# A change to a kernel

A Trainium2 kernel in Tile. Each change is traced through the code before it is run; then its result is given, and at the end why.

## The inputs

From the reference program:

~~~python
D_MODEL = 1024
BATCH = 1
SEQ = 256
DEPTH = 1
CHUNK = 64
Q_BLOCK = 128
MEM_LEN = 256
MEM_HEADS = 4
MEM_DIM = D_MODEL // MEM_HEADS
FOX_DIM = 64
FOX_W = D_MODEL // 4
FOX_HEADS = FOX_W // FOX_DIM
DIFF_QK_DIM = 32
DIFF_V_DIM = 2 * DIFF_QK_DIM
DIFF_W = D_MODEL // 4
DIFF_HEADS = DIFF_W // DIFF_V_DIM
HGRN_DIM = 128
HGRN_W = D_MODEL - FOX_W - DIFF_W
HGRN_HEADS = HGRN_W // HGRN_DIM
MIX_W = FOX_W + DIFF_W + HGRN_W
IN_SIZES = (FOX_W, FOX_W, FOX_W, FOX_HEADS, DIFF_W, DIFF_W, DIFF_W, HGRN_W, HGRN_W, HGRN_W, HGRN_W)
IN_W = sum(IN_SIZES)
N_EXPERTS = 16
N_GROUPS = 4
EXPERTS_PER_GROUP = N_EXPERTS // N_GROUPS
TOP_K = 2
EXPERT_FF = D_MODEL // 2
ALPHA = (2 * DEPTH) ** 0.25
BETA = (8 * DEPTH) ** -0.25
LN_EPS = 1e-5
kernel_name = 'hybrid_fox_diff_hgrn2_moe_encoder'
_drawn_inputs = setup_inputs
def setup_inputs(seed: int = 0) -> dict:
    key = jax.random.key(seed)
    ks = jax.random.split(key, 26)
    f32 = jnp.float32
    def nrm(k, shape, scale):
        return jax.random.normal(k, shape, f32) * scale
    d = D_MODEL
    return {
        'x': nrm(ks[0], (BATCH, SEQ, d), 1.0),
        'mem': nrm(ks[1], (BATCH, MEM_LEN, d), 1.0),
        'ln_in_g': 1.0 + nrm(ks[2], (d,), 0.02),
        'ln_in_b': nrm(ks[3], (d,), 0.02),
        'w_in': nrm(ks[4], (DEPTH, d, IN_W), d ** -0.5),
        'fox_fb': jax.random.uniform(ks[5], (DEPTH, FOX_HEADS), f32, 1.0, 3.0),
        'lam_q1': nrm(ks[6], (DEPTH, DIFF_QK_DIM), 0.1),
        'lam_k1': nrm(ks[7], (DEPTH, DIFF_QK_DIM), 0.1),
        'lam_q2': nrm(ks[8], (DEPTH, DIFF_QK_DIM), 0.1),
        'lam_k2': nrm(ks[9], (DEPTH, DIFF_QK_DIM), 0.1),
        'diff_norm_g': 1.0 + nrm(ks[10], (DEPTH, DIFF_V_DIM), 0.02),
        'hgrn_lb': nrm(ks[11], (DEPTH, HGRN_W), 0.1),
        'hgrn_norm_g': 1.0 + nrm(ks[12], (DEPTH, HGRN_DIM), 0.02),
        'w_out': nrm(ks[13], (DEPTH, MIX_W, d), BETA * MIX_W ** -0.5),
        'mem_wq': nrm(ks[14], (DEPTH, d, d), d ** -0.5),
        'mem_wk': nrm(ks[15], (DEPTH, d, d), d ** -0.5),
        'mem_wv': nrm(ks[16], (DEPTH, d, d), d ** -0.5),
        'mem_wo': nrm(ks[17], (DEPTH, d, d), BETA * d ** -0.5),
        'router_w': nrm(ks[18], (d, N_EXPERTS), d ** -0.5),
        'router_b': nrm(ks[19], (N_EXPERTS,), 0.01),
        'w1': nrm(ks[20], (DEPTH, N_EXPERTS, d, EXPERT_FF), d ** -0.5),
        'w3': nrm(ks[21], (DEPTH, N_EXPERTS, d, EXPERT_FF), d ** -0.5),
        'w2': nrm(ks[22], (DEPTH, N_EXPERTS, EXPERT_FF, d), BETA * EXPERT_FF ** -0.5),
        'ln_g': 1.0 + nrm(ks[23], (DEPTH, 3, d), 0.02),
        'ln_b': nrm(ks[24], (DEPTH, 3, d), 0.02),
    }
def setup_inputs(seed=0):
    import zlib
    import numpy as np
    out = dict(_drawn_inputs(seed))
    spreads = {}
    factors = {'lam_q1': 2.692,
     'lam_k1': 2.687,
     'lam_k2': 8.0,
     'diff_norm_g': 3.487,
     'hgrn_norm_g': 3.507}
    for name, (base, spread) in spreads.items():
        noise = np.random.default_rng([zlib.crc32(name.encode()), seed]).standard_normal(out[name].shape)
        drawn = base * np.exp(spread * noise) if base else spread * noise
        out[name] = jnp.asarray(drawn.astype(out[name].dtype))
    for name, factor in factors.items():
        out[name] = (out[name] * factor).astype(out[name].dtype)
    return out
~~~

## The kernel

This version passes the check below. Parts that the changes do not touch are left out, as marked.

~~~python
import math
from contextlib import ExitStack
import concourse.bass as bass
import concourse.tile as tile
from concourse import mybir
from concourse.masks import make_identity
from concourse._compat import with_exitstack
F32 = mybir.dt.float32
F32R = mybir.dt.float32r
BF = mybir.dt.bfloat16
I32 = mybir.dt.int32
AF = mybir.ActivationFunctionType
OP = mybir.AluOpType
AX = mybir.AxisListType
PSUM = bass.MemoryType.PSUM
P = 128
T = 256
D = 1024
KT = 8
NE = 16
FF = 512
CAP = 64
ALPHA = 2.0 ** 0.25
IALPHA = 1.0 / ALPHA
EPS = 1e-5
LAM_INIT = 0.2
NEG = -1e30
SLOT = 8 * 260
@with_exitstack
def encoder_kernel(
# ... lines 31 to 33 left out
    diff_norm_g, hgrn_norm_g, w_out, mem_wq, mem_wk, mem_wv, mem_wo,
    router_w, router_b, w1, w3, w2, ln_g, ln_b,
    out,
    dbg=None,
):
    nc = tc.nc
    V, S, G, TE = nc.vector, nc.scalar, nc.gpsimd, nc.tensor
    def tap(name, ap):
        if dbg is not None and name in dbg:
            nc.sync.dma_start(dbg[name], ap)
    x, mem, w_in, w_out = x[0], mem[0], w_in[0], w_out[0]
    mem_wq, mem_wk, mem_wv, mem_wo = mem_wq[0], mem_wk[0], mem_wv[0], mem_wo[0]
# ... lines 46 to 49 left out
    const = ctx.enter_context(tc.tile_pool(name="const", bufs=1))
    small = ctx.enter_context(tc.tile_pool(name="small", bufs=6))
    keep = ctx.enter_context(tc.tile_pool(name="keep", bufs=1))
    ringa = ctx.enter_context(tc.tile_pool(name="ringa", bufs=1))
    ps_ctx = ExitStack()
    pp_ = ps_ctx.enter_context(tc.tile_pool(name="pp", bufs=1, space=PSUM))
    pools = [None]
    ws = ctx.enter_context(tc.tile_pool(name="ws", bufs=1))
    xa = ctx.enter_context(tc.tile_pool(name="xa", bufs=1))
    mix_ctx = ExitStack()
    mix = mix_ctx.enter_context(tc.tile_pool(name="mix", bufs=1, side="right"))
    NA, NB_, NC_ = 3, 7, 6
    cnt = [0]
    class Ring:
        def __init__(self, slots):
            self.slots, self.pos = slots, 0
        def next(self, n=SLOT):
            pool, tag, bufs = self.slots[self.pos % len(self.slots)]
            self.pos += 1
            cnt[0] += 1
            return pool.tile([P, n], F32, tag=tag, name=f"w_{cnt[0]}", bufs=bufs)
    class Slots:
        def __init__(self, pool, tag, n, shape, dt=F32):
            self.pool, self.shape, self.dt = pool, shape, dt
            self.free = [f"{tag}{i}" for i in range(n)]
            self.held = {}
        def get(self, name):
            if not self.free:
                return None
            tag = self.free.pop(0)
            cnt[0] += 1
            t = self.pool.tile(self.shape, self.dt, tag=tag, name=f"{name}_{cnt[0]}", bufs=1)
            self.held[id(t)] = (tag, t)
            return t
        def need(self, name):
            while True:
                t = self.get(name)
                if t is not None:
                    return t
                yield "wait"
        def put(self, t):
            self.free.append(self.held.pop(id(t))[0])
    b1 = Slots(pp_, "b1", 2, [P, 512])
    b2 = Slots(pp_, "b2", 2, [P, 1024])
# ... lines 94 to 96 left out
    def t8(tag, dt=F32):
        cnt[0] += 1
        return xa.tile([P, KT, T], dt, tag=f"t8{tag}", name=f"t8{tag}_{cnt[0]}", bufs=1)
    def sm(shape, name, dt=F32):
        cnt[0] += 1
        return small.tile(shape, dt, tag=f"sm_{'_'.join(map(str, shape))}_{dt}", name=f"{name}_{cnt[0]}")
    def ps1(name):
        cnt[0] += 1
        return pools[0].tile([P, 512], F32, tag="p1", name=f"{name}_{cnt[0]}")
    xz = keep.tile([P, 2, D], F32, tag="xz", name="xz")
    mt = t8("A").rearrange("p k t -> p (k t)").rearrange("p (b c) -> p b c", b=2)
    for tb in range(2):
        nc.sync.dma_start(mt[:, tb, :], mem[tb * P:(tb + 1) * P, :])
    rows0 = []
    for i, a in enumerate((ln_in_g, ln_in_b)):
        rows0.append(x4.get(f"row{i}"))
        S.dma_start(rows0[i][0:1, :], a.unsqueeze(0))
    def load_w(src, c0, n, parts=1):
        t = ring.next()
        tv = t[:, :KT * n].rearrange("p (k n) -> p k n", k=KT)
        sv = src[:, c0:c0 + n].rearrange("(k p) n -> p k n", p=P)
        for i in range(parts):
            k = slice(i * KT // parts, (i + 1) * KT // parts)
            nc.sync.dma_start(tv[:, k, :], sv[:, k, :])
        return t, n
    S.preload_act_table_set("natural_log_exp_and_others")
    ident = const.tile([P, P], F32, tag="ident", name="ident")
    make_identity(nc, ident)
    gb0 = ws.tile([P, 2, D], F32, tag="act", name="gb0", bufs=1)
    for i in range(2):
        G.partition_broadcast(gb0[:, i, :], rows0[i][0:1, :])
        x4.put(rows0[i])
    identb = const.tile([P, P], BF, tag="identb", name="identb")
    make_identity(nc, identb)
    epsc = const.tile([P, 2], F32, tag="epsc", name="epsc")
    G.memset(epsc[:, 0:1], EPS)
    G.memset(epsc[:, 1:2], EPS * IALPHA * IALPHA)
    rowU = mix.tile([P, 2, P], F32, tag="rowU", name="rowU")
    G.memset(rowU, 1.0)
    G.affine_select(out=rowU[:, 0, :], in_=rowU[:, 0, :], compare_op=OP.is_ge, fill=0.0,
                    base=0, pattern=[[1, P]], channel_multiplier=-1)
    rowG = mix.tile([P, 2, P], F32, tag="rowG", name="rowG")
    G.memset(rowG, 8.0)
    G.affine_select(out=rowG[:, 1, :], in_=rowG[:, 1, :], compare_op=OP.is_gt, fill=0.0,
                    base=0, pattern=[[-1, P]], channel_multiplier=1)
    foxm = mix.tile([P, 2, 2, P], BF, tag="foxm", name="foxm")
    G.memset(foxm, 0.0)
    for i in range(2):
        G.affine_select(out=foxm[:, i, 1, :], in_=foxm[:, i, 1, :], compare_op=OP.is_ge,
                        fill=NEG, base=0, pattern=[[-1, P]], channel_multiplier=1)
    dfm = mix.tile([P, 3, P], BF, tag="dfm", name="dfm")
# ... lines 148 to 150 left out
    LEVELS = [128, 64, 32, 16, 8, 4, 2]
    lmask = {}
    for B in LEVELS[2:]:
        h = B // 2
        m = mix.tile([P, P // B, h], BF, tag=f"lm{B}", name=f"lm{B}")
        G.memset(m, 1.0)
        G.affine_select(out=m, in_=m, compare_op=OP.is_ge, fill=0.0, base=0,
                        pattern=[[-B, P // B], [0, h]], channel_multiplier=1)
        G.affine_select(out=m, in_=m, compare_op=OP.is_ge, fill=0.0, base=h - 1,
                        pattern=[[B, P // B], [0, h]], channel_multiplier=-1)
        lmask[B] = m.rearrange("p a b -> p (a b)")
    ones_seg = mix.tile([P, 8, 64], BF, tag="ones_seg", name="ones_seg")
    G.memset(ones_seg, 1.0)
    G.memset(ones_seg[:, :, 0:1], 0.0)
    strict = const.tile([P, 2, P], BF, tag="strict", name="strict")
    G.memset(strict, 1.0)
    G.affine_select(out=strict[:, 0, :], in_=strict[:, 0, :], compare_op=OP.is_gt, fill=0.0,
                    base=0, pattern=[[1, P]], channel_multiplier=-1)
    iota1 = const.tile([P, CAP], F32, tag="iota1", name="iota1")
    G.iota(iota1, pattern=[[1, CAP]], base=1, channel_multiplier=0,
           allow_small_or_imprecise_dtypes=True)
    grp16 = const.tile([P, NE], F32, tag="grp16", name="grp16")
    G.iota(grp16, pattern=[[1, 4], [0, 4]], base=0, channel_multiplier=0,
           allow_small_or_imprecise_dtypes=True)
    iota16 = const.tile([P, NE], F32, tag="iota16", name="iota16")
    G.iota(iota16, pattern=[[1, NE]], base=0, channel_multiplier=0,
           allow_small_or_imprecise_dtypes=True)
    def load_gb(ln, t):
        gb = t.rearrange("p (a d) -> p a d", a=2)
        for i, a in enumerate((ln_g, ln_b)):
            nc.sync.dma_start(gb[:, i, :], a[0, ln:ln + 1, :].to_broadcast([P, D]))
        return gb
    def rsqrt(dst, v, eps_ap, eps, n, beside=None):
        l = sm([P, n], "rs_l")
        S.activation(l, v, AF.Ln, bias=eps_ap)
        S.activation(dst, l, AF.Exp, scale=-0.5)
        if beside:
            beside()
        a = sm([P, n], "rs_a")
        V.scalar_tensor_tensor(a, v, eps, dst, op0=OP.add, op1=OP.mult)
        V.tensor_mul(a, a, dst)
        V.tensor_scalar(a, a, -0.5, 1.5, op0=OP.mult, op1=OP.add)
        V.tensor_mul(dst, dst, a)
    def ln_rows(dst, z, st, gb, eps_i, eps, then=None):
# ... lines 195 to 197 left out
        def first(half):
            c = slice(512 * half, 512 * half + 512)
            zc = z[half] if isinstance(z, list) else z[:, c]
            V.scalar_tensor_tensor(dst[:, c], zc, mv[:, 0:1], gb[:, 0, c], op0=OP.subtract, op1=OP.mult)
        rsqrt(r, mv[:, 1:2], epsc[:, eps_i:eps_i + 1], eps, 1, lambda: first(0))
        for half in range(2):
            c = slice(512 * half, 512 * half + 512)
            if half:
                first(1)
            V.scalar_tensor_tensor(dst[:, c], dst[:, c], r, gb[:, 1, c], op0=OP.mult, op1=OP.add)
            if then is not None:
                then(c)
            yield
    def do_split(full, a):
        hi, lo = a
        S.copy(hi, full)
        V.tensor_sub(lo, full, hi.bitcast(F32))
    def to_T(src, tb, a=None, full=None):
        c0, c1 = tb * P, (tb + 1) * P
        pss = []
        for half in range(2):
            ps = ps1("tr") if pools[0] else (yield from b1.need("tr"))
            for k in range(4):
                kt = 4 * half + k
                TE.transpose(ps[:, k * P:(k + 1) * P], src[:, kt * P:(kt + 1) * P], ident)
            pss.append(ps)
        yield
        for half, ps in enumerate(pss):
            k0, k1 = half * 4, half * 4 + 4
            i = ps.rearrange("p (k t) -> p k t", k=4)
            if full is None:
                do_split(i, [q[:, k0:k1, c0:c1] for q in a])
            elif half == 0:
                S.copy(full[:, k0:k1, c0:c1], i)
            else:
                V.tensor_copy(full[:, k0:k1, c0:c1], i)
            if not pools[0]:
                b1.put(ps)
    def split_w(j, half):
        t, n = j.w
        if half == 0:
            cnt[0] += 1
            j.ws = tuple(ws.tile([P, SLOT], F32R, tag=tag, name=f"{tag}_{cnt[0]}", bufs=2) for tag in ("wh", "wl"))
        sl = slice(half * 4 * n, (half + 1) * 4 * n)
        S.copy(j.ws[0][:, sl], t[:, sl])
        eng = G if f"{j.key}.{half}" in POOL_HALVES else V
        eng.tensor_sub(j.ws[1][:, sl], t[:, sl], j.ws[0][:, sl].bitcast(F32))
    def parts(j):
        return tuple(a[:, :KT * j.n].rearrange("p (k n) -> p k n", k=KT) for a in j.ws)
    def proj_a(o, w, cb, a):
        wh, wl = w
        ah, al = a
        c = slice(cb * P, (cb + 1) * P)
        for kt in range(KT):
            TE.matmul(o, wh[:, kt, c], ah[:, kt, :], start=(kt == 0), stop=False)
            TE.matmul(o, wh[:, kt, c], al[:, kt, :], start=False, stop=False)
        for kt in range(KT):
            TE.matmul(o, wl[:, kt, c], ah[:, kt, :], start=False, stop=(kt == KT - 1))
    def proj_b(o, w, tb, a, part=range(KT), first=True, last=True):
        wh, wl = w
        ah, al = a
        c = slice(tb * P, (tb + 1) * P)
        for n, kt in enumerate(part):
            TE.matmul(o, ah[:, kt, c], wh[:, kt, :], start=(first and n == 0), stop=False)
            TE.matmul(o, al[:, kt, c], wh[:, kt, :], start=False, stop=False)
        for n, kt in enumerate(part):
            TE.matmul(o, ah[:, kt, c], wl[:, kt, :], start=False, stop=(last and n == len(part) - 1))
    LOGEXP, SILU = "natural_log_exp_and_others", "silu_and_others"
    def preload(name):
        x = S.preload_act_table_set(name)
        if pools[0]:
            tc.keep_in_program_order(x)
    class Halves:
        def __init__(self, lo, hi):
            self.t = lo, hi
        def __getitem__(self, i):
            p, k, c = i
            if isinstance(k, int):
                return self.t[k // 4][p, k % 4, c]
            return self.t[k.start // 4][p, slice(k.start % 4, k.stop - k.start // 4 * 4), c]
    def act(dt=F32R):
        cnt[0] += 1
        return ws.tile([P, KT, T], dt, tag="act", name=f"act_{cnt[0]}", bufs=1)
    def act4(dt=F32R):
        cnt[0] += 1
        return ws.tile([P, 4, T], dt, tag="act4", name=f"act4_{cnt[0]}", bufs=2)
    def act_pair():
        return act(), Halves(act4(), act4())
    class Job:
        def __init__(self, name, src, c0, n, half, after=None):
            self.name, self.src, self.c0, self.n, self.half, self.after = name, src, c0, n, half, after
    WAIT = "wait"
    jobs, done, active = [], set(), []
    n_load, n_split, n_run = [0], [0], [0]
    AHEAD = NA
    def loads_ahead(n):
        while n_load[0] < min(n, len(jobs)):
            j = jobs[n_load[0]]
            j.w = load_w(j.src, j.c0, j.n, parts=2 if n_load[0] == 0 else 1)
            n_load[0] += 1
    def splits_ahead(n):
        while n_split[0] < min(n, 2 * len(jobs)):
            split_w(jobs[n_split[0] // 2], n_split[0] % 2)
            n_split[0] += 1
    def start(*gens):
        active.extend(gens)
    def tick():
        todo = list(active)
        while todo:
            blocked, moved = [], False
            for g in todo:
                n = len(active)
                try:
                    if next(g) == WAIT:
                        blocked.append(g)
                    else:
                        moved = True
                except StopIteration:
                    active.remove(g)
                    moved = True
                    n -= 1
                blocked += active[n:]
            todo = blocked if moved else []
    def run_half(half, beside=tick, first=False):
        i = n_run[0]
        j = jobs[i]
# ... lines 324 to 330 left out
        if half:
            j.after(j)
            done.add(j.name)
            n_run[0] += 1
    def run(n=1, extra=None, first=False):
        for _ in range(n):
            for half in range(2):
                run_half(half, first=first)
            if extra:
                extra()
    def drain():
        while active:
            tick()
    def begin(g):
        next(g)
        start(g)
    def finish(g):
        for _ in g:
            pass
    def until(*names):
        while not all(n in done for n in names):
            yield WAIT
    def rows2(t):
        return t.rearrange("p k t -> p (k t)").rearrange("p (b c) -> p b c", b=2)
    def job_a(name, src, c0, a, evac):
        def half(j, cb):
            if cb == 0:
                j.ps = bj.get(name)
            proj_a(j.ps[:, cb * T:(cb + 1) * T], parts(j), cb, a)
        def after(j):
            evac(j.ps.rearrange("p (a t) -> p a t", a=2))
            bj.put(j.ps)
        jobs.append(Job(name, src, c0, 256, half, after))
    def job_b(name, src, c0, a, evac):
        def half(j, tb):
            if tb == 0:
                j.ps = bj.get(name)
            proj_b(j.ps[:, tb * 256:(tb + 1) * 256], parts(j), tb, a)
        def after(j):
            evac(j.ps.rearrange("p (a t) -> p a t", a=2))
            bj.put(j.ps)
        jobs.append(Job(name, src, c0, 256, half, after))
    def to(op, dst):
        return lambda ps: op(dst, ps)
    def silu(dst, src):
        S.activation(dst, src, AF.Silu)
# ... lines 377 to 379 left out
    hc = mix.tile([P, 4, T], F32, tag="hc", name="hc")
    fq = mix.tile([P, 2, T], F32, tag="fq", name="fq")
    fk = mix.tile([P, 2, T], F32, tag="fk", name="fk")
    fv = mix.tile([P, 2, 256], F32, tag="fv", name="fv")
    dq = mix.tile([P, 2, T], F32, tag="dq", name="dq")
    dk = mix.tile([P, 2, T], F32, tag="dk", name="dk")
    dv = mix.tile([P, 2, 256], F32, tag="dv", name="dv")
    lf = const.tile([P, 2, 4], F32, tag="lf", name="lf")
    h = keep.tile([P, 2, D], F32, tag="h", name="h")
    blk1 = mix.tile([P, P], F32, tag="blk1", name="blk1")
# ... lines 390 to 392 left out
    hold = {}
    def hq(): return hold["hq"]
    def hk(): return hold["hk"]
    def hv(): return rows2(hold["hvg"][:, 0:4, :])
    def hgs(): return rows2(hold["hvg"][:, 4:8, :])
    def bc(ap, n):
        return ap.to_broadcast(list(ap.shape[:-1]) + [n])
    def hf_chain(i, ps):
        t = yield from x4.need("hfe")
# ... lines 402 to 405 left out
        S.activation(e, psv, AF.Abs)
        S.activation(e, e, AF.Exp, scale=-1.0)
        S.activation(e, e, AF.Ln, bias=1.0)
        yield
        V.scalar_tensor_tensor(l, psv, 0.0, e, op0=OP.min, op1=OP.subtract)
        V.scalar_tensor_tensor(k, psv, -1.0, l, op0=OP.mult, op1=OP.add)
        b1.put(ps)
        S.activation(k, k, AF.Exp)
        V.tensor_tensor_scan(hc[:, 2 * i:2 * i + 2, :].rearrange("p a t -> p (a t)"),
                             ones_seg.rearrange("p a b -> p (a b)"),
                             l.rearrange("p a t -> p (a t)"), 0.0, op0=OP.mult, op1=OP.add)
        x4.put(t)
        done.add(f"hc{i}")
    def job_hf(i):
        def half(j, cb):
            if cb == 0:
                j.ps = b1.get("hf")
            proj_a(j.ps[:, cb * T:(cb + 1) * T], parts(j), cb, hT)
        def after(j):
            if i == 0:
                preload(LOGEXP)
            start(hf_chain(i, j.ps))
        jobs.append(Job(f"hf{i}", w_in, 2052 + 256 * i, 256, half, after))
    def job_fv():
        def half(j, tb):
            ps = bj.get("fv")
            proj_b(ps[:, :260], parts(j), tb, hT)
            j.pss = ([] if tb == 0 else j.pss) + [ps]
        def after(j):
            for tb, ps in enumerate(j.pss):
                V.tensor_add(lf[:, tb, :], ps[:, 256:260], fb)
                V.tensor_copy(fv[:, tb, :], ps[:, :256])
                bj.put(ps)
            fe = sm([P, 2, 4], "fe")
            S.activation(fe, lf, AF.Abs)
            S.activation(fe, fe, AF.Exp, scale=-1.0)
            S.activation(fe, fe, AF.Ln, bias=1.0)
            V.scalar_tensor_tensor(lf, lf, 0.0, fe, op0=OP.min, op1=OP.subtract)
        jobs.append(Job("fv", w_in, 512, 260, half, after))
    def job_hi(i):
        job_b(f"hi{i}", w_in, 2564 + 256 * i, hT,
              lambda ps: V.tensor_copy(hv()[:, :, 256 * i:256 * i + 256], ps))
    def job_hg(i):
        def half(j, tb):
            if tb == 0:
                j.ps = bj.get("hg")
            proj_b(j.ps[:, tb * 256:(tb + 1) * 256], parts(j), tb, hT)
        jobs.append(Job(f"hg{i}", w_in, 3076 + 256 * i, 256, half, lambda j: begin(hg_chain(i, j.ps))))
    def hg_chain(i, ps):
        e = hgs()[:, :, 256 * i:256 * i + 256]
        psv = ps.rearrange("p (a t) -> p a t", a=2)
        S.activation(e, psv, AF.Abs)
        S.activation(e, e, AF.Exp, scale=-1.0)
        S.activation(e, e, AF.Ln, bias=1.0)
        yield
        V.scalar_tensor_tensor(e, psv, 0.0, e, op0=OP.min, op1=OP.subtract)
        S.activation(e, e, AF.Exp)
        yield
        V.tensor_mul(e, e, psv)
        bj.put(ps)
    def job_hq(i):
        job_a(f"hq{i}", w_in, 1540 + 256 * i, hT, lambda ps: silu(hq()[:, 2 * i:2 * i + 2, :], ps))
    def job_mv(i):
        def evac(ps):
            if "mv" not in hold:
                hold["mv"] = rows2(t8("A"))
            V.tensor_copy(hold["mv"][:, :, 256 * i:256 * i + 256], ps)
        job_b(f"mv{i}", mem_wv, 256 * i, memT, evac)
    def job_mk(i):
        job_a(f"mk{i}", mem_wk, 256 * i, memT, to(S.copy, kT[:, 2 * i:2 * i + 2, :]))
    def job_mq(i):
        def evac(ps):
            if "qT" not in hold:
                hold["qT"] = t8("B")
            S.copy(hold["qT"][:, 2 * i:2 * i + 2, :], ps)
        job_a(f"mq{i}", mem_wq, 256 * i, h1T, evac)
    sts = {}
    def res_mm(ln, j, i, tb, a):
        proj_b(j.ps[:, :256], parts(j), tb, a)
    def res_out(ln, j, i, tb, ps=None):
        c = slice(256 * i, 256 * i + 256)
        if (ln, tb) not in sts:
            sts[ln, tb] = const.tile([P, 4, 6], F32, tag=f"st{ln}{tb}", name=f"st{ln}{tb}")
        V.scalar_tensor_tensor(xz[:, tb, c], j.ps[:, :256] if ps is None else ps, IALPHA, h[:, tb, c],
                               op0=OP.mult, op1=OP.add)
        V.bn_stats(sts[ln, tb][:, i, :], xz[:, tb, c])
    def job_res(ln, wsrc, i, a):
        def half(j, tb):
            if tb == 1:
                res_out(ln, j, i, 0)
                bj.put(j.ps)
            j.ps = bj.get(f"z{i}")
            res_mm(ln, j, i, tb, a)
        def after(j):
            res_out(ln, j, i, 1)
            bj.put(j.ps)
        jobs.append(Job(f"z{ln}{i}", wsrc, 256 * i, 256, half, after))
    yTs, h1T, at = [], [], []
    ORDER = ("mk0 mk1 mk2 hq0 hq1 hf0 hf1 dq dk dv fv fq fk hg0 hi0 hg1 hi1 mk3 mv0 "
# ... lines 505 to 507 left out
    for name in ORDER:
        if name == "fv":
            job_fv()
        elif name in ("dq", "dk", "fq", "fk"):
            c0 = {"dq": 772, "dk": 1028, "fq": 0, "fk": 256}[name]
            job_a(name, w_in, c0, hT, to(S.copy, {"dq": dq, "dk": dk, "fq": fq, "fk": fk}[name]))
        elif name == "dv":
            job_b(name, w_in, 1284, hT, to(V.tensor_copy, dv))
        else:
            makers[name[:2]](int(name[2]))
        jobs[-1].key = name
    POOL_HALVES = "mo2.1 mo3.1".split()
    loads_ahead(1)
    nc.sync.dma_start(xz[:, 0, :], x[0:P, :])
    loads_ahead(2)
    nc.sync.dma_start(xz[:, 1, :], x[P:2 * P, :])
    rw = const.tile([P, KT, NE], F32, tag="rw", name="rw")
    rb = const.tile([P, NE], F32, tag="rb", name="rb")
    fb = const.tile([P, 4], F32, tag="fb", name="fb")
    vc = const.tile([P, 2], F32, tag="vc", name="vc")
    lamv = const.tile([P, 4, 32], F32, tag="lamv", name="lamv")
    def small_loads():
        nc.sync.dma_start(fb, fox_fb.to_broadcast([P, 4]))
        for i, a in enumerate((lam_q1, lam_k1, lam_q2, lam_k2)):
            nc.sync.dma_start(lamv[:, i, :], a.to_broadcast([P, 32]))
        nc.sync.dma_start(vc[:, 0:1], hgrn_norm_g.rearrange("o p -> p o"))
        for i in range(2):
            nc.sync.dma_start(vc[64 * i:64 * i + 64, 1:2], diff_norm_g.rearrange("o p -> p o"))
        nc.sync.dma_start(rw, router_w.rearrange("(k p) e -> p k e", p=P))
        nc.sync.dma_start(rb, router_b.unsqueeze(0).to_broadcast([P, NE]))
    for tb in range(2):
        finish(to_T(mt[:, tb, :], tb, memT))
    def ln_in_chain(tb):
        st = sm([P, 2, 6], "st")
        for c in range(2):
            V.bn_stats(st[:, c, :], xz[:, tb, c * 512:(c + 1) * 512])
        yield
        yield from ln_rows(h[:, tb, :], xz[:, tb, :], st, gb0, 0, EPS)
        yield from to_T(h[:, tb, :], tb, hT)
# ... lines 547 to 555 left out
    A = hA[:, :1024].rearrange("p (n t) -> p n t", n=8)
    A01 = hA[:, 1024:1536].rearrange("p (n t) -> p n t", n=4)
    G.memset(hA[:, :1024], 0.0)
    def apply_level(sp, B):
        hB = B // 2
        o = hA[:, :1024].rearrange("p (n b x) -> p n b x", n=8, x=B)[:, :, :, hB:]
        i = sp.rearrange("p (n b x) -> p n b x", n=8, x=hB)
        if B >= 64:
            for b in range(P // B):
                r = slice(b * B, b * B + hB)
                V.tensor_copy(o[r, :, b, :], i[r, :, b, :])
        else:
            m = lmask[B].bitcast(mybir.dt.int16).unsqueeze(1).to_broadcast([P, 8, 64])
            V.copy_predicated(o, m.rearrange("p n (b x) -> p n b x", x=hB), i)
    def level_chain(B):
        X = yield from x4.need(f"X{B}")
# ... lines 572 to 618 left out
    def diag_chain():
        sp = yield from b2.need("Sd")
        kf, qf = (a.rearrange("p a t -> p (a t)") for a in (hk(), hq()))
        for n in range(8):
            c = slice(n * P, (n + 1) * P)
            TE.matmul(sp[:, c], kf[:, c], qf[:, c], start=True, stop=True)
        yield
        V.copy_predicated(A, identb.bitcast(mybir.dt.int16).unsqueeze(1).to_broadcast([P, 8, P]),
                          sp.rearrange("p (n t) -> p n t", n=8))
        b2.put(sp)
        levels_left.discard(0)
# ... lines 630 to 641 left out
        for tb in range(2):
# ... lines 643 to 653 left out
        S.activation(sq, po, AF.Square, scale=math.sqrt(1.0 / 128))
# ... lines 655 to 670 left out
        for tb in range(2):
# ... lines 672 to 677 left out
    def y_ready():
        yield from until("hq0", "hq1", "hg0", "hg1", "hf0", "hf1", "hi0", "hi1", "dq", "dk", "dv", "fq", "fk", "fv")
        if not yTs:
            yTs.extend((t8("B", F32R), t8("C", F32R)))
    def softmax_rows(ps_view, dst_view, nh, scale, name):
        mx = sm([P, nh], name + "mx")
        V.reduce_max(mx, ps_view, axis=AX.X)
        nm = sm([P, nh], name + "nm")
        V.tensor_scalar_mul(nm, mx, -scale)
        se = sm([P, nh], name + "se")
        for i in range(nh):
            S.activation(dst_view[:, i], ps_view[:, i], AF.Exp, scale=scale,
                         bias=nm[:, i:i + 1], accum_out=se[:, i:i + 1])
        return se
    def fox_chain():
        yield from until("fv", "fq", "fk")
        L = mix.tile([P, 4, 3, P], F32, tag="w6", name="L", bufs=1)
# ... lines 695 to 699 left out
        fP = mix.tile([P, 1536], F32, tag="fP", name="fP", bufs=1)
        pvs = []
        for tb in range(2):
# ... lines 703 to 748 left out
        PT = mix.tile([P, 1536], F32, tag="w6", name="PT", bufs=1)
        PT0 = PT[:, :1024].rearrange("p (h t) -> p h t", h=4)
        PT1 = PT[:, 1024:1536].rearrange("p (h t) -> p h t", h=4)
        for tb, sb in ((0, 0), (1, 0), (1, 1)):
# ... lines 753 to 764 left out
        for pr in range(2):
# ... lines 766 to 775 left out
    DSC = 32 ** -0.5
    dst = {}
    def diff_prep():
        dg8 = const.tile([P, 1], F32, tag="dg8", name="dg8")
        V.tensor_scalar_mul(dg8, vc[:, 1:2], 1.0 - LAM_INIT)
        V.tensor_mul(lamv[:, 0, :], lamv[:, 0, :], lamv[:, 1, :])
        V.tensor_mul(lamv[:, 1, :], lamv[:, 2, :], lamv[:, 3, :])
        ls = sm([P, 2], "ls")
        V.reduce_sum(ls, lamv[:, 0:2, :], axis=AX.X)
        S.activation(ls, ls, AF.Exp)
        lam = const.tile([P, 1], F32, tag="lam", name="lam")
        V.scalar_tensor_tensor(lam, ls[:, 0:1], LAM_INIT, ls[:, 1:2], op0=OP.add, op1=OP.subtract)
        dst["lam"], dst["g"] = lam, dg8
# ... lines 789 to 810 left out
        for tb in range(2):
# ... lines 812 to 814 left out
        for tb in range(2):
# ... lines 816 to 822 left out
        for tb in range(2):
            V.tensor_scalar(e[:, 1, cs[tb]], e[:, 1, cs[tb]], se[:, 1, tb:tb + 1], None, op0=OP.mult)
        for tb in range(2):
# ... lines 826 to 839 left out
        rows = slice(64 * hj, 64 * hj + 64)
# ... lines 841 to 864 left out
        S.activation(rs, rs, AF.Exp, scale=-0.5)
# ... lines 866 to 875 left out
    def diffs():
        yield from until("dq", "dk")
        diff_prep()
        for hd in range(4):
            start(diff_chain(hd))
            yield
            yield
# ... lines 883 to 887 left out
    rb_pool = ctx.enter_context(tc.tile_pool(name="ringb", bufs=1, side="right"))
    ering = Ring([(rb_pool, f"wb{i}", 1) for i in range(NB_ - 1)])
    gb1 = load_gb(0, rb_pool.tile([P, 2048], F32, tag=f"wb{NB_ - 1}", name="gb1", bufs=1))
    def load_chunk(e, i, r=None):
        tv = (r or ering).next(2048).rearrange("p (k n) -> p k n", k=4)
        if i < 4:
            src = (w1, w3)[i // 2][e, 512 * (i % 2):512 * (i % 2) + 512, :]
        else:
            src = w2[e, :, 512 * (i - 4):512 * (i - 4) + 512]
        nc.sync.dma_start(tv, src.rearrange("(k p) n -> p k n", p=P))
        return tv
    echunks = []
    for pr in range(NE // 2):
# ... lines 901 to 904 left out
    def expert_chunks(n):
        for _ in range(min(n, len(echunks) - n_chunk[0])):
            e, i = echunks[n_chunk[0]]
            experts[e // 2][e % 2][i] = load_chunk(e, i)
            n_chunk[0] += 1
    def expert_ahead(pr):
        expert_chunks(12 * (pr + 1) - n_chunk[0])
    EPSA = EPS * IALPHA * IALPHA
    LEAD = 8
    WARM = (4, 2, 2, 2, 6)
    def run_to(name, extra=None):
        while n_run[0] < len(ORDER) and ORDER[n_run[0]] != name:
            run(extra=extra)
    one_chunk = lambda: expert_chunks(1) if n_chunk[0] < NB_ - 1 else None
    def ln1_chain(tb):
        yield from ln_rows(h[:, tb, :], xz[:, tb, :], sts[0, tb], gb1, 1, EPSA)
        yield from to_T(h[:, tb, :], tb, h1T)
# ... lines 922 to 931 left out
        for tb in range(2):
# ... lines 933 to 967 left out
    def go(*heads):
        for hd in heads:
            next(mem[hd], None)
# ... lines 971 to 989 left out
    def part(n, hd):
        for tb in range(2):
            proj_b(js[n].ps[:, tb * 256:(tb + 1) * 256], parts(js[n]), tb, at, range(2 * hd, 2 * hd + 2),
                   hd == 0 and tb == 0, hd == 3 and tb == 1)
    go(0, 3, 1, 3)
    part(0, 0)
# ... lines 996 to 1005 left out
    finish(mem[3])
    ering.slots += [(xa, f"t8{t}", 1) for t in "FB"]
    expert_chunks(NB_ + 4 - n_chunk[0])
    splits_ahead(2 * i + 6)
    for tb in range(2):
# ... lines 1011 to 1014 left out
    for tb in range(2):
# ... lines 1016 to 1024 left out
    scores = const.tile([P, 2, NE], F32, tag="scores", name="scores")
    selb = const.tile([P, 2, NE], BF, tag="selb", name="selb")
    gate = const.tile([P, 2, NE], F32, tag="gate", name="gate")
    pos = const.tile([P, 2, NE], F32, tag="pos", name="pos")
    pgT = const.tile([P, 2, P], F32R, tag="pgT", name="pgT")
    poh = const.tile([P, 2, 2 * P], F32R, tag="poh", name="poh")
    gs8 = const.tile([P, 2, 8], F32, tag="gs8", name="gs8")
    V.memset(gs8, NEG)
    pp = pp_.tile([P, 1024], F32, tag="b20", name="pos", bufs=1)
    lgs = [pp_.tile([P, 1024], F32, tag="b21", name="lg", bufs=1)]
    def logits(tb, kts):
        lg = lgs[tb][:, :NE]
        for kt in kts:
            TE.matmul(lg, h2T[:, kt, tb * P:(tb + 1) * P], rw[:, kt, :], start=(kt == 0), stop=(kt == KT - 1))
    def route(tb):
        z = sm([P, NE], "z")
        S.activation(z, lgs[tb][:, :NE], AF.Exp, scale=-1.0)
        yield
        V.tensor_scalar_add(z, z, 1.0)
# ... lines 1044 to 1058 left out
        def top(src, n):
            m8 = sm([P, 8], "m8")
            i8 = sm([P, 8], "i8", mybir.dt.uint32)
            f8 = sm([P, 8], "f8")
            V.max(m8, src)
            yield
            V.max_index(i8, m8, src)
            yield
            V.tensor_copy(f8[:, 0:n], i8[:, 0:n])
            yield
            return f8
        f8 = yield from top(gs8[:, tb, :], 1)
        pen = sm([P, NE], "pen")
        V.tensor_scalar(pen, grp16, f8[:, 0:1], NEG, op0=OP.not_equal, op1=OP.mult)
        yield
        V.tensor_add(pen, pen, bf)
# ... lines 1075 to 1079 left out
        V.scalar_tensor_tensor(se, iota16, f8[:, 1:2], se, op0=OP.is_equal, op1=OP.add)
        o = pp[:, tb * NE:(tb + 1) * NE]
        if tb == 0:
            TE.matmul(o, strict[:, 0, :], selb[:, 0, :], start=True, stop=True)
        else:
            TE.matmul(o, strict[:, 1, :], selb[:, 0, :], start=True, stop=False)
            TE.matmul(o, strict[:, 0, :], selb[:, 1, :], start=False, stop=True)
        yield
        V.scalar_tensor_tensor(pos[:, tb, :], o, 1.0, selb[:, tb, :], op0=OP.add, op1=OP.mult)
        yield
    def gates(tb):
        oh = sm([P, NE], "oh")
        V.tensor_mul(oh, selb[:, tb, :], scores[:, tb, :])
        gsum = sm([P, 1], "gsum")
        V.reduce_sum(gsum, oh, axis=AX.X)
        V.reciprocal(gsum, gsum)
        V.tensor_scalar(gate[:, tb, :], oh, gsum, IALPHA, op0=OP.mult, op1=OP.mult)
    h2p = [None, None]
    def gather_mm(q, tb, xgs):
        V.tensor_tensor(poh[:, tb].rearrange("p (e c) -> p e c", e=4),
                        iota1.unsqueeze(1).to_broadcast([P, 4, CAP]),
                        bc(pos[:, tb, 4 * q:4 * q + 4].unsqueeze(2), CAP), op=OP.is_equal)
        for kt in range(KT):
            for i in range(2):
                TE.matmul(xgs[kt // 2][:, kt % 2 * 256:(kt % 2 + 1) * 256], h2p[i][:, tb, kt * P:(kt + 1) * P],
                          poh[:, tb], start=(tb == 0 and kt % 2 == 0 and i == 0),
                          stop=(tb == 1 and kt % 2 == 1 and i == 1))
    def tr_half(tb, half):
        ps = b1.get("tr")
        for k in range(4):
            kt = 4 * half + k
            TE.transpose(ps[:, k * P:(k + 1) * P], h[:, tb, kt * P:(kt + 1) * P], ident)
        S.copy(h2T[:, 4 * half:4 * half + 4, tb * P:(tb + 1) * P], ps.rearrange("p (k t) -> p k t", k=4))
        b1.put(ps)
    def warm(n):
        for _ in range(n):
            TE.matmul(wm[:, :P], ident, ident, start=True, stop=True)
    def z_mm(n, tb):
        j = js[n]
        j.ps = (bj if tb else b1).get("z")
        res_mm(1, j, 2 + n, tb, at)
    def z_out(n, tb):
        res_out(1, js[n], 2 + n, tb)
        (bj if tb else b1).put(js[n].ps)
    z_mm(0, 0)
    z_out(0, 0)
# ... lines 1126 to 1132 left out
    z_mm(1, 1)
    ering.slots += ring.slots + [(ws, "wl", 2)] * 2
    expert_chunks(NA + 2)
    ering.slots += [(xa, "t8A", 1), (xa, "t8C", 1)]
    tr_half(0, 0)
    tr_half(0, 1)
    logits(0, range(KT))
    z_out(1, 1)
    wm = bj.get("wm")
    lgs.append(bj.get("lg"))
    warm(WARM[0])
    r0, r1 = route(0), route(1)
# ... lines 1145 to 1147 left out
    h2p[0] = ws.tile([P, 2, D], F32R, tag="act", name="h2hi", bufs=1)
# ... lines 1149 to 1158 left out
    h2p[1] = keep.tile([P, 2, D], F32R, tag="xz", name="h2lo")
    G.tensor_sub(h2p[1][:, 0, :], h[:, 0, :], h2p[0][:, 0, :].bitcast(F32))
    for _ in range(LEAD):
# ... lines 1162 to 1165 left out
    for _ in r0:
# ... lines 1167 to 1173 left out
    for tb in range(2):
# ... lines 1175 to 1178 left out
    xg4 = ws.tile([P, KT, 2 * P], F32, tag="wh", name="xg4", bufs=2)
    def gather_out(xgs):
        for i in range(4):
            (S.copy, V.tensor_copy)[i % 2](xg4[:, 2 * i:2 * i + 2, :], xgs[i].rearrange("p (k t) -> p k t", k=2))
    gather_out(xgs0)
    pc = pp[:, 2 * NE:3 * NE]
    TE.matmul(pc, strict[:, 1, :], selb[:, 0, :], start=True, stop=False)
    TE.matmul(pc, strict[:, 1, :], selb[:, 1, :], start=False, stop=True)
    cmax = sm([P, 1], "cmax")
    V.reduce_max(cmax, pc, axis=AX.X)
    cmaxi = const.tile([P, 1], I32, tag="cmaxi", name="cmaxi")
    V.tensor_copy(cmaxi, cmax)
    preload(SILU)
    expert_chunks(2)
    man_ctx.close()
    ps_ctx.close()
    pools[0] = ctx.enter_context(tc.tile_pool(name="p8", bufs=8, space=PSUM, reuse_waits="tile"))
    yhl = ws.tile([P, 2, 512], F32R, tag="act4", name="yhl", bufs=2)
    pk = ws.tile([P, 4, 256], F32, tag="act4", name="pk", bufs=2)
    ering.slots.append((ws, "wh", 2))
    gsl = const.tile([P, NE // 2], F32, tag="gsl", name="gsl")
    def gather(q):
        xgs = [ps1("xg") for _ in range(4)]
        for tb in range(2):
            gather_mm(q, tb, xgs)
        gather_out(xgs)
    def by_slots(pr):
        gt = ps1("gt")
        p = poh[:, :, pr % 2 * P:(pr % 2 + 1) * P].bitcast(F32)
        for tb in range(2):
            TE.transpose(gt[:, tb * P:(tb + 1) * P], p[:, tb], ident)
        for tb in range(2):
            TE.matmul(gt[:, 2 * P:2 * P + 2], p[:, tb], gate[:, tb, 2 * pr:2 * pr + 2], start=(tb == 0), stop=(tb == 1))
        V.tensor_copy(pgT, gt[:, :2 * P].rearrange("p (b t) -> p b t", b=2))
        for ee in range(2):
            r = slice(64 * ee, 64 * ee + 64)
            V.tensor_copy(gsl[r, pr:pr + 1], gt[r, 2 * P + ee:2 * P + ee + 1])
    def stage1(pr, ee, we):
        hp = []
        for wi in range(2):
            hps = ps1(f"h{wi}")
            for kt in range(KT):
                for half in range(2):
                    TE.matmul(hps[64 * half:64 * half + 64, :256], xg4[:, kt, (2 * (pr % 2) + ee) * CAP:(2 * (pr % 2) + ee + 1) * CAP],
                              we[2 * wi + kt // 4][:, kt % 4, half * 256:half * 256 + 256],
                              start=(kt == 0), stop=(kt == KT - 1))
            hp.append(hps)
        hid = pk[:, ee]
        S.activation(hid, hp[0][:, :256], AF.Silu)
        V.tensor_mul(hid, hid, hp[1][:, :256])
    def hid_T(ee):
        hid = pk[:, ee]
        hps = ps1("hidT")
        for c in range(2):
            TE.transpose(hps[:, c * P:(c + 1) * P], hid[:, c * P:(c + 1) * P], ident)
        hidT = pk[:, 2 + ee].rearrange("p (c f s) -> p c f s", c=2, f=2)
        S.copy(hidT, hps[:, :2 * P].rearrange("p (c f s) -> p c f s", c=2, f=2))
        return hidT
    def stage2(pr, hidTs, wss, cps):
        for half in range(2):
            c = slice(half * 512, half * 512 + 512)
            yp = ps1("y")
            for kt in range(4):
                for ee in range(2):
                    TE.matmul(yp[64 * ee:64 * ee + 64, :], hidTs[ee][:, kt % 2, kt // 2, :],
                              wss[ee][4 + half][:, kt, :], start=(kt == 0), stop=(kt == 3))
            S.activation(yhl[:, 0], yp, AF.Copy, scale=gsl[:, pr:pr + 1])
            V.scalar_tensor_tensor(yhl[:, 1], yp, gsl[:, pr:pr + 1], yhl[:, 0].bitcast(F32),
                                   op0=OP.mult, op1=OP.subtract)
            for tb in range(2):
                cp = ps1("cp") if cps is None else cps[tb][half]
                for i in range(2):
                    TE.matmul(cp, pgT[:, tb, :], yhl[:, i], start=(cps is None and i == 0), stop=(i == 1))
                if cps is None:
                    V.tensor_add(h[:, tb, c], cp, h[:, tb, c])
    def overflow(slots):
        hx, hid2 = (slots[i][0].tile([P, 2048], F32, tag=slots[i][1], name=f"ov{i}", bufs=slots[i][2])
                    for i in range(2))
        hx = hx.rearrange("p (k t) -> p k t", k=KT)
        hid2 = hid2.rearrange("p (a b c) -> p a b c", a=2, b=2)
        wr = Ring(slots[2:])
        for tb in range(2):
            finish(to_T(h2p[0][:, tb, :].bitcast(F32), tb, full=hx))
            for half in range(2):
                ps = ps1("otr")
                for k in range(4):
                    kt = 4 * half + k
                    TE.transpose(ps[:, k * P:(k + 1) * P], h2p[1][:, tb, kt * P:(kt + 1) * P].bitcast(F32), ident)
                o = hx[:, 4 * half:4 * half + 4, tb * P:(tb + 1) * P]
                V.tensor_add(o, o, ps.rearrange("p (k t) -> p k t", k=4))
        go = scores
        V.tensor_scalar(go, pos, float(CAP), None, op0=OP.is_gt)
        V.tensor_mul(go, go, gate)
        for e in range(NE):
            for wi in range(2):
                we = [load_chunk(e, 2 * wi + i, wr) for i in range(2)]
                for tb in range(2):
                    hps = ps1(f"oh{wi}")
                    for kt in range(KT):
                        TE.matmul(hps, hx[:, kt, tb * P:(tb + 1) * P], we[kt // 4][:, kt % 4, :],
                                  start=(kt == 0), stop=(kt == KT - 1))
                    if wi == 0:
                        S.activation(hid2[:, 0, tb], hps, AF.Silu)
                    else:
                        V.tensor_mul(hid2[:, 0, tb], hid2[:, 0, tb], hps)
            for tb in range(2):
                tp = ps1("ohT")
                for c in range(4):
                    TE.transpose(tp[:, c * P:(c + 1) * P], hid2[:, 0, tb, c * P:(c + 1) * P], ident)
                V.tensor_copy(hid2[:, 1, tb], tp)
            we = [load_chunk(e, 4 + i, wr) for i in range(2)]
            for tb in range(2):
                for half in range(2):
                    c = slice(half * 512, half * 512 + 512)
                    yp = ps1("oy")
                    for kt in range(4):
                        TE.matmul(yp, hid2[:, 1, tb, kt * P:(kt + 1) * P], we[half][:, kt, :],
                                  start=(kt == 0), stop=(kt == 3))
                    V.scalar_tensor_tensor(h[:, tb, c], yp, go[:, tb, e:e + 1], h[:, tb, c],
                                           op0=OP.mult, op1=OP.add)
    LAST = NE // 2 - 1
    rv = nc.values_load(cmaxi[0:1, 0:1], min_val=0, max_val=T)
    for pr in range(NE // 2):
        expert_ahead(pr + 1)
        if pr == LAST:
            n = len(ering.slots)
            rest = [ering.slots[(ering.pos + i) % n] for i in range(n - 12)]
            gb3, rows = (rest[i][0].tile([P, 2048], F32, tag=rest[i][1], name=f"gb3{i}", bufs=rest[i][2])
                         for i in range(2))
            gb3 = gb3.rearrange("p (a d) -> p a d", a=2)
            for i, a in enumerate((ln_g, ln_b)):
                nc.sync.dma_start(rows[0:1, i * D:(i + 1) * D], a[0, 2:3, :])
                G.partition_broadcast(gb3[:, i, :], rows[0:1, i * D:(i + 1) * D])
            with tc.If(rv > CAP):
                overflow(rest[1:])
        wss = experts[pr]
        stage1(pr, 0, wss[0])
        by_slots(pr)
        stage1(pr, 1, wss[1])
        hidTs = [hid_T(0)]
        if pr % 2 and pr < LAST:
            gather(pr // 2 + 1)
        hidTs.append(hid_T(1))
        cps = None
        if pr == LAST:
            preload(LOGEXP)
            cps = [[ps1("cp"), ps1("cp")] for _ in range(2)]
            for tb in range(2):
                for half in range(2):
                    TE.matmul(cps[tb][half], ident, h[:, tb, half * 512:half * 512 + 512],
                              start=True, stop=False)
        stage2(pr, hidTs, wss, cps)
    for tb in range(2):
        st = sm([P, 2, 6], "st")
        for half in range(2):
            V.bn_stats(st[:, half, :], cps[tb][half])
        finish(ln_rows(h[:, tb, :], cps[tb], st, gb3, 1, EPSA,
                       lambda c: nc.sync.dma_start(out[tb * P:(tb + 1) * P, c], h[:, tb, c])))
_INS = ['x', 'mem', 'ln_in_g', 'ln_in_b', 'w_in', 'fox_fb', 'lam_q1', 'lam_k1', 'lam_q2', 'lam_k2',
        'diff_norm_g', 'hgrn_norm_g', 'w_out', 'mem_wq', 'mem_wk', 'mem_wv', 'mem_wo',
        'router_w', 'router_b', 'w1', 'w3', 'w2', 'ln_g', 'ln_b']
_OUTS = [((1, 256, 1024), 'float32')]
def kernel(**inputs):
    import numpy as _np
    import concourse.bacc as _bacc
    import concourse.tile as _tile
    from concourse import mybir as _mybir
    from concourse.bass_utils import run_bass_kernel_spmd as _run
    nc = _bacc.Bacc("TRN2", target_bir_lowering=False, num_devices=1)
    arrays, args = {}, []
    for name in _INS:
        a = _np.ascontiguousarray(inputs[name])
        arrays[f"in_{name}_dram"] = a
        args.append(nc.dram_tensor(f"in_{name}_dram", a.shape, _mybir.dt.from_np(a.dtype), kind="ExternalInput").ap())
    for i, (shape, dtype) in enumerate(_OUTS):
        dt = _mybir.dt.from_np(_np.dtype(dtype))
        args.append(nc.dram_tensor(f"out_{i}_dram", shape, dt, kind="ExternalOutput").ap())
    with _tile.TileContext(nc) as tc:
        encoder_kernel(tc, *args)
    r = _run(nc, [arrays], core_ids=[0])
    got = tuple(r.results[0][f"out_{i}_dram"] for i in range(len(_OUTS)))
    return got[0]
~~~

## The check

Each version is built for the chip and then run in the instruction-level simulator with its race detector on. The run must end, and the outputs must be finite and agree with the reference within bounds. A version can fail by a data race, a semaphore race, a deadlock, NaN or inf, wrong values, a read of memory that it has not written, or a refusal by the build. The simulator fills memory that was never written with NaN and refuses most reads of bytes that still belong to an earlier tile. Tile gives a tile its slot at its first write; tiles of one tag take their slots in the order in which the code first writes them, while other ready work may be reordered; a deadlock over slots is found when the kernel is built.

## Change 1, to the kernel above

~~~diff
--- before.py
+++ after.py
@@ -264,9 +264,7 @@
             TE.matmul(o, ah[:, kt, c], wl[:, kt, :], start=False, stop=(last and n == len(part) - 1))
     LOGEXP, SILU = "natural_log_exp_and_others", "silu_and_others"
     def preload(name):
-        x = S.preload_act_table_set(name)
-        if pools[0]:
-            tc.keep_in_program_order(x)
+        S.preload_act_table_set(name)
     class Halves:
         def __init__(self, lo, hi):
             self.t = lo, hi
@@ -1234,23 +1232,24 @@
         hidT = pk[:, 2 + ee].rearrange("p (c f s) -> p c f s", c=2, f=2)
         S.copy(hidT, hps[:, :2 * P].rearrange("p (c f s) -> p c f s", c=2, f=2))
         return hidT
-    def stage2(pr, hidTs, wss, cps):
-        for half in range(2):
-            c = slice(half * 512, half * 512 + 512)
-            yp = ps1("y")
-            for kt in range(4):
-                for ee in range(2):
-                    TE.matmul(yp[64 * ee:64 * ee + 64, :], hidTs[ee][:, kt % 2, kt // 2, :],
-                              wss[ee][4 + half][:, kt, :], start=(kt == 0), stop=(kt == 3))
-            S.activation(yhl[:, 0], yp, AF.Copy, scale=gsl[:, pr:pr + 1])
-            V.scalar_tensor_tensor(yhl[:, 1], yp, gsl[:, pr:pr + 1], yhl[:, 0].bitcast(F32),
-                                   op0=OP.mult, op1=OP.subtract)
-            for tb in range(2):
-                cp = ps1("cp") if cps is None else cps[tb][half]
-                for i in range(2):
-                    TE.matmul(cp, pgT[:, tb, :], yhl[:, i], start=(cps is None and i == 0), stop=(i == 1))
-                if cps is None:
-                    V.tensor_add(h[:, tb, c], cp, h[:, tb, c])
+    def stage2(pr, half, hidTs, wss):
+        yp = ps1("y")
+        for kt in range(4):
+            for ee in range(2):
+                TE.matmul(yp[64 * ee:64 * ee + 64, :], hidTs[ee][:, kt % 2, kt // 2, :],
+                          wss[ee][4 + half][:, kt, :], start=(kt == 0), stop=(kt == 3))
+        return yp
+    def split_y(pr, yp):
+        S.activation(yhl[:, 0], yp, AF.Copy, scale=gsl[:, pr:pr + 1])
+        V.scalar_tensor_tensor(yhl[:, 1], yp, gsl[:, pr:pr + 1], yhl[:, 0].bitcast(F32),
+                               op0=OP.mult, op1=OP.subtract)
+    def combine(half, tb, cp=None):
+        c = slice(half * 512, half * 512 + 512)
+        o = ps1("cp") if cp is None else cp
+        for i in range(2):
+            TE.matmul(o, pgT[:, tb, :], yhl[:, i], start=(cp is None and i == 0), stop=(i == 1))
+        if cp is None:
+            V.tensor_add(h[:, tb, c], o, h[:, tb, c])
     def overflow(slots):
         hx, hid2 = (slots[i][0].tile([P, 2048], F32, tag=slots[i][1], name=f"ov{i}", bufs=slots[i][2])
                     for i in range(2))
@@ -1297,37 +1296,49 @@
                     V.scalar_tensor_tensor(h[:, tb, c], yp, go[:, tb, e:e + 1], h[:, tb, c],
                                            op0=OP.mult, op1=OP.add)
     LAST = NE // 2 - 1
-    rv = nc.values_load(cmaxi[0:1, 0:1], min_val=0, max_val=T)
-    for pr in range(NE // 2):
-        expert_ahead(pr + 1)
-        if pr == LAST:
-            n = len(ering.slots)
-            rest = [ering.slots[(ering.pos + i) % n] for i in range(n - 12)]
-            gb3, rows = (rest[i][0].tile([P, 2048], F32, tag=rest[i][1], name=f"gb3{i}", bufs=rest[i][2])
-                         for i in range(2))
-            gb3 = gb3.rearrange("p (a d) -> p a d", a=2)
-            for i, a in enumerate((ln_g, ln_b)):
-                nc.sync.dma_start(rows[0:1, i * D:(i + 1) * D], a[0, 2:3, :])
-                G.partition_broadcast(gb3[:, i, :], rows[0:1, i * D:(i + 1) * D])
-            with tc.If(rv > CAP):
-                overflow(rest[1:])
+    def pair(pr, cps=None):
         wss = experts[pr]
         stage1(pr, 0, wss[0])
-        by_slots(pr)
         stage1(pr, 1, wss[1])
         hidTs = [hid_T(0)]
+        if pr:
+            for tb in range(2):
+                combine(1, tb)
+        hidTs.append(hid_T(1))
+        by_slots(pr)
         if pr % 2 and pr < LAST:
             gather(pr // 2 + 1)
-        hidTs.append(hid_T(1))
-        cps = None
-        if pr == LAST:
-            preload(LOGEXP)
-            cps = [[ps1("cp"), ps1("cp")] for _ in range(2)]
-            for tb in range(2):
-                for half in range(2):
-                    TE.matmul(cps[tb][half], ident, h[:, tb, half * 512:half * 512 + 512],
-                              start=True, stop=False)
-        stage2(pr, hidTs, wss, cps)
+        yp = stage2(pr, 0, hidTs, wss)
+        split_y(pr, yp)
+        yp = stage2(pr, 1, hidTs, wss)
+        for tb in range(2):
+            combine(0, tb, cps and cps[tb][0])
+        split_y(pr, yp)
+    rv = nc.values_load(cmaxi[0:1, 0:1], min_val=0, max_val=T)
+    with tc.manual_schedule():
+        for pr in range(LAST):
+            expert_ahead(pr + 1)
+            pair(pr)
+        n = len(ering.slots)
+        rest = [ering.slots[(ering.pos + i) % n] for i in range(n - 12)]
+        gb3, rows = (rest[i][0].tile([P, 2048], F32, tag=rest[i][1], name=f"gb3{i}", bufs=rest[i][2])
+                     for i in range(2))
+        gb3 = gb3.rearrange("p (a d) -> p a d", a=2)
+        for i, a in enumerate((ln_g, ln_b)):
+            nc.sync.dma_start(rows[0:1, i * D:(i + 1) * D], a[0, 2:3, :])
+            G.partition_broadcast(gb3[:, i, :], rows[0:1, i * D:(i + 1) * D])
+    with tc.If(rv > CAP):
+        overflow(rest[1:])
+    with tc.manual_schedule():
+        preload(LOGEXP)
+        cps = [[ps1("cp"), ps1("cp")] for _ in range(2)]
+        pair(LAST, cps)
+        for tb in range(2):
+            for half in range(2):
+                TE.matmul(cps[tb][half], ident, h[:, tb, half * 512:half * 512 + 512],
+                          start=True, stop=False)
+        for tb in range(2):
+            combine(1, tb, cps[tb][1])
     for tb in range(2):
         st = sm([P, 2, 6], "st")
         for half in range(2):
~~~

### Trace

1. The hunks, in order.
 - `preload`: drops the guarded `tc.keep_in_program_order(x)`. It touches the activation table only.
 - `stage2` is split into `stage2` (y matmuls, one `p1` bank), `split_y` (writes `yhl` from `yp`, `gsl`) and `combine` (`pgT`, `yhl` into a `cp` bank, then `h`).
 - The loop body becomes `pair`: `by_slots` and `gather` move after both `hid_T` calls, and half 1's combine moves into the next pair.
 - Pairs 0 to 6 and the `gb3` loads sit in one `tc.manual_schedule()`, `tc.If(rv > CAP)` stands outside, and pair 7 sits in a second manual schedule.
 - The four identity matmuls into `cps` move from before the last `stage2` to after `pair(LAST, cps)`.

2. Preload. Pairs 0 to 6 use Silu and Copy. `preload(LOGEXP)` now precedes the Silu of pair 7. Could Silu read the wrong set? The Trainium skill (ScalarE: Activation LUTs) says a back-end pass places a load before every activation that needs one. The extra switches cost time. No value follows from this.

3. Does the deferred combine read the right `pgT`? Pair 0 skips it (`if pr:`). Its `by_slots(0)` writes `pgT`, and `combine(0, tb)` reads it. In pair 1, `combine(1, tb)` runs before `by_slots(1)`, so `pgT` still holds pair 0. Pair 4 behaves alike with pair 3's. Pair 7 applies pair 6's half 1 with cp None, adding into `h[:, tb, 512:1024]`. Closed by the line order inside `pair`.

4. `yhl`. In pair 0, `split_y` writes half 0, both `combine(0, tb)` read it, then the second `split_y` overwrites with half 1. That content lasts until the next pair's `combine(1, tb)`, and that pair's first `split_y` comes later. `yp` is rebound only after the first `split_y` has used it. `gsl[:, pr:pr + 1]` is written by `by_slots(pr)` before either split. Nothing is lost.

5. `poh` and `xg4`. In pair 1 (odd), `by_slots(1)` reads `poh[:, :, 128:256]`, and then `gather(1)` rewrites `poh`. Both `stage1` calls have read `xg4` before `gather_out` rewrites it. For pairs 3 and 5 the calls are `gather(2)` and `gather(3)`. For pair 7 `pr < LAST` is false. All 16 experts are covered. `pk` is rewritten by the next `stage1` only after `stage2` has read the transposes.

6. Weight slots. `expert_ahead(pr + 1)` asks for 12*(pr+2) chunks: 24 at pr = 0, and 96 at pr = 6. The dropped call at pr = 7 would have loaded nothing, since 96 chunks are already out, so `ering.pos` is the same when `rest` is formed. Could the loads for pair pr+1 wait on pair pr's readers while standing ahead of them? The loads are on the sync queue and the matmuls on TensorE; pair pr's chunks were all requested a pair earlier. TensorE does not wait on the later loads, so the queue unblocks as it runs. What `manual_schedule` does beyond keeping order is not visible here, and no cycle follows from the printed lines.

7. `tc.If` between the schedules. `overflow` adds into `h` while pair 6's half 1 is still pending in `yhl`. Addition into `h` commutes, and `overflow` writes neither `yhl` nor `pgT`. `rest[1:]` again begins at the slot of `rows`, whose last reader is the `partition_broadcast` before it. No fault.

8. PSUM count in pair 7. The four `cps` get slots at first write. The half-0 pair is first written in `combine(0, tb, cps[tb][0])`. At that time two `cps` and at most two `yp` are live, four of 8 banks. The half-1 pair is first written by the identity matmuls, when earlier working tiles are free. There is room.

9. Does each `cps` group start before it accumulates? For half 0, tb 0:
 - `combine(0, 0, cps[0][0])` gives `o = cp`, and `start=(cp is None and i == 0)` is False for both i. Two matmuls add pair 7's half-0 result, the second with stop True.
 - After `pair` returns, the code issues `TE.matmul(cps[tb][half], ident, h[:, tb, half * 512:half * 512 + 512], start=True, stop=False)`.
 - Nothing is issued to `cps[0][0]` afterwards: the closing loop calls `combine(1, tb, cps[tb][1])` only.
 The Trainium skill (PSUM) says a matmul with the first flag clears the bits of the bank and overwrites its output. The output here is all 512 columns by 128 partitions. So `cps[0][0]` ends as plain `h[:, 0, 0:512]`, and `cps[1][0]` likewise.

10. Can reordering rescue it? Both are TensorE writes to one tile inside a manual schedule, and matmuls start and complete in program order per that skill. The identity matmul is always last, so the contribution of experts 14 and 15 in columns 0 to 511 is always lost.

11. Half 1 for contrast: `h[:, tb, 512:1024]` got pair 6's share in `pair(LAST)`, the identity matmul starts the bank, and `combine(1, tb, cps[tb][1])` adds pair 7 on top. That half is right. `h[:, tb, 0:512]` holds pairs 0 to 6, because each `combine(0, tb)` before the last adds straight away.

12. Is the intermediate state itself a fault? The first half-0 matmuls go with start False into a bank reused from an earlier `p1` tile. Where written bits are set from that use, they accumulate onto old finite sums; where clear, they overwrite. The accumulation could be taken as a read of an earlier tile's bytes. `gather_mm` also writes fresh columns of a tile with start False, but after a start has cleared the bank, so it does not settle this. Either way the old sum is erased by the identity matmul, so it leaves no trace in the output.

13. Size of the loss. `bn_stats(st[:, half, :], cps[tb][half])` and `ln_rows` read the short sum. Experts 14 and 15 are two of 16 with TOP_K 2, so about 32 tokens each would be chosen on average. Such tokens miss a gated expert output over half their columns, and the row mean and variance shift too. This is a full term of the sum, well above rounding, and finite.

14. Weighing. The slot order, `pgT`, `yhl`, `poh` and `xg4` hold. The certain fault is the late start True over `cps[tb][0]`. It leaves the half-0 sums wrong on every schedule. A refusal of the start-False accumulation over an earlier tile's bytes would come sooner, but it rests on how the simulator treats the accumulate. The forecast is wrong values, with that stale read as the next candidate.

Verdict before the run: it gives wrong values (chance of passing: 3 in 100).

### Result

The version read memory that it had not written, or went out of bounds.

~~~text
RuntimeError: Attempt to read data for psum tensor cp_772_5877 (id: 378) accessed memory that's potentially conflicting with
  - h1_779_5934 (line 105, id: 385)
~~~

## Trying a fix

Step 9 found the late start and step 12 the stale read. `cp_772_5877` (id 378) is `cps[0][0]`; seven tiles later, `h1_779_5934` (id 385, its line 105) is pair 7's second `h1`, whose bank it took. Half 0 needs its identity matmul before `pair(LAST, cps)`.

~~~diff
--- before.py
+++ after.py
@@ -1333,9 +1333,9 @@
         preload(LOGEXP)
         cps = [[ps1("cp"), ps1("cp")] for _ in range(2)]
+        for tb in range(2):
+            TE.matmul(cps[tb][0], ident, h[:, tb, 0:512], start=True, stop=False)
         pair(LAST, cps)
         for tb in range(2):
-            for half in range(2):
-                TE.matmul(cps[tb][half], ident, h[:, tb, half * 512:half * 512 + 512],
-                          start=True, stop=False)
+            TE.matmul(cps[tb][1], ident, h[:, tb, 512:1024], start=True, stop=False)
         for tb in range(2):
             combine(1, tb, cps[tb][1])
~~~

Half 0 of `h` is complete through pair 6 before pair 7, so its banks start with the full sum and `combine(0, tb, cps[tb][0])` adds. Half 1 still starts after pair 6's deferred share. The two half-0 tiles now hold two of 8 banks throughout pair 7; six remain, and each working tile is released by earlier-issued readers. A fault in the manual schedules that the stopped run hid is the remaining risk. Chance of passing: 88 in 100.

The patched version passed the check.

The run confirms that starting half 0 before pair 7 removes the refused read and gives right outputs; no separate run tested the half-1 matmuls, and the patched version was not run on a chip. The patch cures the fault, but holds two banks through pair 7. "Half 0 needs its identity matmul before `pair(LAST, cps)`" is too strict: a place inside `pair`, ahead of `combine(0, tb, ...)`, would also do.

## Why change 1 failed

The rule that decides is the Trainium skill's (PSUM): without the first flag, a matmul adds where the written bit is set, and an add is a read. The check refuses such a read of an earlier tile's bytes.

The original kernel issued the identity matmuls before its last `stage2`. A chip would be harmed too (not run): the late `start=True` would overwrite the stale sums together with pair 7's half-0 result.

The trace in hindsight. Step 9 found the right lines, but step 12 misjudged what is met first. It said "The accumulation could be taken as a read of an earlier tile's bytes" and closed with "it leaves no trace in the output". That weighs the outputs, though the stated check also refuses a read of bytes that still belong to an earlier tile, when it happens.

Step 12 also left the bits open ("where clear, they overwrite"). From the second `h1` of pair 7 to its last `y` are eight `p1` tiles, so with `bufs=8` taken in turn (likely) the first half-0 combine falls on that `h1` bank. It was written over `hps[64 * half:64 * half + 64, :256]` with `start=(kt == 0)`, so its bits are set there on all four quadrants. Even without assuming turn order, the full-width combine meets set bits in any bank last used by one of pair 7's working tiles.

Step 14 then ranked the certain late overwrite above an earlier stop. That second fault, the lost contribution of experts 14 and 15 in columns 0 to 511, is real by the code but was never reached in a run, and the patched version does not have it.

To carry over. When a change moves the `start=True` matmul of a PSUM group, find the group's first issued matmul: if it has start False in a reused bank, name the bank's previous tile and the columns whose bits it set, because the refused read comes before any wrong output.
